# A change to a kernel

A Trainium2 kernel in Tile for eight cores. Each change is traced through the code before it is run; then its result is given, and at the end why.

## The inputs

From the reference program:

~~~python
D_MODEL = 1024
BATCH = 1
SEQ = 1024
DEPTH = 2
CHUNK = 64
Q_BLOCK = 128
A_HEADS = 8
A_HEAD_DIM = 64
A_WIDTH = A_HEADS * A_HEAD_DIM
IDX_HEADS = 8
IDX_DIM = 64
TOPK_MAX = 256
B_WIDTH = 512
B_GROUPS = 8
SHORT_CONV = 3
C_WIDTH = 512
POOL_WINDOWS = (2, 4, 8, 16)
C_GROUPS = len(POOL_WINDOWS)
C_GROUP_DIM = C_WIDTH // C_GROUPS
D_HEADS = 8
D_NOPE = 64
D_ROPE = 32
D_V = 64
Q_LORA = 384
KV_LORA = 256
ROPE_BASE = 10000.0
D_FF = 2816
FFN_CONV = 3
LN_EPS = 1e-5
RMS_EPS = 1e-6
DN_ALPHA = (2 * DEPTH) ** 0.25
DN_BETA = (8 * DEPTH) ** -0.25
NEG = -1e30
EVEN_SIZES = (A_WIDTH, A_WIDTH, A_WIDTH, IDX_HEADS * IDX_DIM, IDX_DIM, IDX_HEADS,
              B_WIDTH, B_WIDTH, B_WIDTH)
EVEN_IN = sum(EVEN_SIZES)
EVEN_OUT = A_WIDTH + B_WIDTH
ODD_SIZES = (C_WIDTH, Q_LORA, KV_LORA, D_ROPE)
ODD_IN = sum(ODD_SIZES)
ODD_OUT = C_WIDTH + D_HEADS * D_V
N_EVEN = (DEPTH + 1) // 2
N_ODD = DEPTH // 2
kernel_name = "hybrid_streaming_dsa_shortconv_pool_mla"
~~~

The reference program's inputs, by name, type and shape, before any split over the cores:

~~~text
x: bfloat16 [1, 1024, 1024]
c: bfloat16 [1, 1024]
ada_w: bfloat16 [2, 1024, 6144]
ada_b: bfloat16 [2, 6144]
ln_mix_g: bfloat16 [2, 1024]
ln_mix_b: bfloat16 [2, 1024]
ln_ffn_g: bfloat16 [2, 1024]
ln_ffn_b: bfloat16 [2, 1024]
ev_w_in: bfloat16 [1, 1024, 3656]
ev_conv_w: bfloat16 [1, 3, 512]
ev_w_out: bfloat16 [1, 1024, 1024]
od_w_in: bfloat16 [1, 1024, 1184]
pool_w: bfloat16 [1, 4, 128, 128]
pool_scale: bfloat16 [1, 512]
q_norm_g: bfloat16 [1, 384]
w_uq: bfloat16 [1, 384, 768]
kv_norm_g: bfloat16 [1, 256]
w_ukv: bfloat16 [1, 256, 1024]
od_w_out: bfloat16 [1, 1024, 1024]
ffn_w_up: bfloat16 [2, 1024, 5632]
ffn_conv_w: bfloat16 [2, 3, 5632]
ffn_w_down: bfloat16 [2, 2816, 1024]
~~~

## The kernel

This version passes the check below. Parts that the changes do not touch are left out, as marked.

~~~python
import numpy as np
import ml_dtypes
from concourse import mybir
import concourse.bass as bass
from concourse.replica_groups import get_cc_xor_peer_info
AF = mybir.ActivationFunctionType
OP = mybir.AluOpType
AX = mybir.AxisListType
BF = mybir.dt.bfloat16
F16 = mybir.dt.float16
F32 = mybir.dt.float32
I16 = mybir.dt.int16
G8 = [list(range(8))]
BF2, F162 = "bf16 over two banks", "fp16 over two banks"
ALL8 = ("core_a", "core_b", "hbm")
ALPHA = 4 ** 0.25
NEG = -1e30
LN_EPS = 1e-5
RMS_EPS = 1e-6
QS = 96 ** -0.5
def input_shard_spec():
    return {
        "c": (None, ALL8),
        "ada_w": (None, ALL8, None),
        "w_uq": (None, None, ALL8),
        "w_ukv": (None, None, ALL8),
    }
# ... lines 28 to 65 left out
def kernel(tc, ins, outs):
    nc = tc.nc
    V, A, P, T, SY = nc.vector, nc.scalar, nc.gpsimd, nc.tensor, nc.sync
    tabs = {n: nc.inline_tensor(a, name="tab_" + n) for n, a in _tables().items()}
    pid = nc.sync.partition_id()
    def tab(n):
        return tabs[n][bass.ds(pid, 1)].rearrange("o p ... -> (o p) ...")
    import contextlib
    es = contextlib.ExitStack()
    with es:
# ... lines 76 to 81 left out
        def phase(name):
            phs.close()
            ph[0] = phs.enter_context(tc.sbuf_pool(name=name, bufs=1, reuse_waits="tile"))
        def W(shape, name):
            return wp.tile([128] + shape, BF, name=name, tag="W", bufs=11)
        phase("m0")
        pp = es.enter_context(tc.psum_pool(name="pp", bufs=1))
        dp = es.enter_context(tc.tile_pool(name="dr", bufs=1, space=bass.MemoryType.DRAM))
        cnt = [0]
        def big(dt=F32):
            cnt[0] += 1
            if dt in (BF2, F162):
                return pp.tile([128, 2048], BF if dt == BF2 else F16, name=f"big{cnt[0]}", tag="big", bufs=3)
            return pp.tile([128, 1024], dt, name=f"big{cnt[0]}", tag="big", bufs=3)
        def sm(shape=(128, 512), dt=F32):
            cnt[0] += 1
            return pp.tile(list(shape), dt, name=f"sm{cnt[0]}", tag="sm", bufs=2)
        def ptile(shape, dt, name):
            return per.tile(shape, dt, name=name)
        def mtile(shape, dt, name):
            return ph[0].tile(shape, dt, name=name)
        def mt2(shape, dt, tag, bufs=2):
            cnt[0] += 1
            return ph[0].tile(shape, dt, name=f"{tag}{cnt[0]}", tag=tag, bufs=bufs)
        def wtile(shape, dt, tag, bufs=2):
            cnt[0] += 1
            return wk.tile(shape, dt, name=f"{tag}{cnt[0]}", tag=tag, bufs=bufs)
        gate_on = [None]
        def gated(inst):
            gate_on[0] = inst
        def load(dst, src):
            d = SY.dma_start(out=dst, in_=src)
            if gate_on[0] is not None:
                tc.add_manual_dep(d.ins, gate_on[0].ins.name, mybir.DependencyInfo(mybir.DependencyClass.Sync, mybir.DependencyReason.DATA), reason="pace prefetch")
                gate_on[0] = None
            return d
        class Group:
            def __init__(self, outs_):
                self.es = contextlib.ExitStack()
                self.cc = self.es.enter_context(tc.collective(replica_groups=G8, shared_outs=outs_, sems=len(outs_)))
                self.n = 0
            def send(self, out_ap, in_ap, pat, mode):
                r = self.cc.sems[self.n]
                self.n += 1
                inc = self.cc.remote_dma_broadcast_einops(out_ap, in_ap, remote_sem=r, **{mode: pat})
                self.cc.wait_inc(r, inc, acquire=[out_ap])
            def close(self):
                self.es.close()
        AG = ("R p f -> S p R f", "repeat")
# ... lines 131 to 140 left out
        P.dma_start(out=eyeb[:], in_=tabs["eye"][:])
# ... lines 142 to 144 left out
        SY.dma_start(out=x_t[:], in_=ins["x"][0][bass.ds(pid * 128, 128), :])
        x_h = wtile([2, 1024], BF, "row")
        SY.dma_start(out=x_h[:], in_=ins["x"][0][bass.ds(((pid + 7) % 8) * 128 + 126, 2), :])
        smA = ptile([96, 128], BF, "smA")
# ... lines 149 to 153 left out
        def load_small():
            for i, n in enumerate(("ln_mix_g", "ln_mix_b", "ln_ffn_g", "ln_ffn_b")):
                SY.dma_start(out=smB[16 * i:16 * i + 16], in_=ins[n].rearrange("l (b p) -> (l b) p", p=128))
            SY.dma_start(out=smB[64:68], in_=ins["pool_scale"].rearrange("l (b p) -> (l b) p", p=128))
            SY.dma_start(out=smB[68:71], in_=ins["q_norm_g"].rearrange("l (b p) -> (l b) p", p=128))
            SY.dma_start(out=smB[71:73], in_=ins["kv_norm_g"].rearrange("l (b p) -> (l b) p", p=128))
            SY.dma_start(out=smB[73:85], in_=ins["ev_conv_w"][0].rearrange("t (b p) -> (t b) p", p=128))
            for j in range(3):
                SY.dma_start(out=smB[85 + 12 * j:97 + 12 * j], in_=cw[:, bass.ds(fs_sy + 128 * j, 128)])
        wv = ins["ev_w_in"][0].rearrange("(k p) n -> p k n", p=128)
        wcols = {}
        def ld_win(a, b):
            t = W([8, b - a], f"win{a}")
            load(t[:], wv[:, :, a:b])
            wcols[a] = (t, b)
# ... lines 169 to 176 left out
        def ld_wout(src, name):
            sv_ = src.rearrange("(k p) n -> p k n", p=128)
            ts = []
            for hf in range(2):
                t = W([8, 512], f"{name}{hf}")
                load(t[:], sv_[:, :, hf * 512:(hf + 1) * 512])
                ts.append(t)
            return ts
        def wslice(k, col, ncol):
            a = max(c for c in wcols if c <= col)
            t, b = wcols[a]
            assert col + ncol <= b
            return t[:, k, col - a:col - a + ncol]
# ... lines 190 to 192 left out
        V.tensor_copy(cond[:, 0:1], cond32[:])
        V.tensor_tensor(out=cond[:, 1:2], in0=cond32[:], in1=cond[:, 0:1], op=OP.subtract)
        mp = sm((128, 16, 2))
        for b in range(16):
            T.matmul(mp[:, b, :], ada0[:, b * 128:(b + 1) * 128], cond[:], start=True, stop=True)
        mpart = mtile([128, 16], F32, "mpart")
        V.tensor_reduce(out=mpart[:], in_=mp[:], op=OP.add, axis=AX.X)
# ... lines 200 to 230 left out
        def keep_warm(n, w=None):
            d = big()
            for _ in range(n):
                T.matmul(d[0:(128 if w is None else 1), 0:512], eye[:] if w is None else w, eye[:].rearrange("p (o f) -> p o f", o=1).broadcast_to([128, 4, 128]), start=True, stop=True)
# ... lines 235 to 243 left out
        V.tensor_tensor(out=mod[:, 0:16], in0=mod[:, 0:16], in1=adab[:, 0:16], op=OP.add)
        V.tensor_scalar(out=mod[:, 8:16], in0=mod[:, 8:16], scalar1=1.0, scalar2=None, op0=OP.add)
# ... lines 246 to 253 left out
        for k in range(4):
            A.activation(h32[:, k, :], pxo(k), AF.Identity, bias=mod[:, k:k + 1], scale=mod[:, 8 + k:9 + k])
        for k in range(4, 8):
            V.tensor_scalar(out=h32[:, k, :], in0=pxo(k), scalar1=mod[:, 8 + k:9 + k], scalar2=mod[:, k:k + 1], op0=OP.mult, op1=OP.add)
        V.tensor_copy(hT0[:, 4:8, 2:130], h32[:, 4:8, :])
        A.activation(hT0[:, 0:4, 2:130], h32[:, 0:4, :], AF.Copy)
        for g in (1, 0):
            s4 = slice(4 * g, 4 * g + 4)
            V.tensor_tensor(out=hlo[:, s4, :], in0=h32[:, s4, :], in1=hT0[:, s4, 2:130], op=OP.subtract)
        xh = mtile([128, 8, 2], F32, "xh")
        A.activation(xh[:], pxh[:], AF.Copy)
        def evac(i, dst, src, scale=None):
            if i % 2 == 0:
                if scale is None:
                    A.activation(dst, src, AF.Copy)
                else:
                    A.activation(dst, src, AF.Copy, scale=scale)
            else:
                if scale is None:
                    V.tensor_copy(dst, src)
                else:
                    V.tensor_scalar(out=dst, in0=src, scalar1=scale, scalar2=None, op0=OP.mult)
        def projT(ps, col, ncol, n0=2, n1=130):
            for k in range(8):
                T.matmul(ps, wslice(k, col, ncol), hT0[:, k, n0:n1], start=(k == 0), stop=(k == 7))
        def projI(ps, col, ncol):
            for i, hx in enumerate((hT0[:, :, 2:130], hlo)):
                for k in range(8):
                    T.matmul(ps, wki[:, k, col:col + ncol], hx[:, k, :], start=(i + k == 0), stop=(i == 1 and k == 7))
# ... lines 283 to 285 left out
        A.activation(kimine[:, 0, :], pk[:], AF.Copy)
        kilo = V.tensor_tensor(out=kimine[:, 1, :], in0=pk[:], in1=kimine[:, 0, :], op=OP.subtract)
        g0.send(kiT_f, kimine[:].rearrange("p a f -> p (a f)"), *AG)
        gated(kilo)
# ... lines 290 to 306 left out
        A.activation(qiT[:, 0], pq4, AF.Copy)
        V.tensor_tensor(out=qiT[:, 1], in0=pq4, in1=qiT[:, 0], op=OP.subtract)
        pw = sm((128, 8))
        for i, hx in enumerate((hT0[:, :, 2:130], hlo)):
# ... lines 311 to 313 left out
        V.tensor_scalar(out=wi[:], in0=pw[:], scalar1=float(8 ** -0.5 * 64 ** -0.5), scalar2=None, op0=OP.mult)
# ... lines 315 to 320 left out
        for h in range(8):
            pr = big()
            po = 64 * (h % 2)
            for hf in range(2):
                r4 = slice(4 * hf, 4 * hf + 4)
                ps = pr[:, hf * 512:(hf + 1) * 512]
                qh, ql = qiT[po:po + 64, 0, h // 2, :], qiT[po:po + 64, 1, h // 2, :]
# ... lines 328 to 338 left out
        V.tensor_tensor(out=sc[:], in0=sc[:], in1=relp[1][:], op=OP.add)
# ... lines 340 to 357 left out
        V.tensor_scalar(out=srt[:], in0=scI, scalar1=31, scalar2=0x7FFFFFFF, op0=OP.arith_shift_right, op1=OP.bitwise_and)
        V.tensor_tensor(out=srt[:], in0=srt[:], in1=scI, op=OP.bitwise_xor)
# ... lines 360 to 372 left out
        def count4(it):
            A.activation(junk, key[:], AF.Sign, bias=thr3[:, 2:3], accum_out=cnt3[:, 2:3])
            for i in range(2):
                V.tensor_scalar(out=mb[:], in0=key[:], scalar1=thr3[:, i:i + 1], scalar2=0.0, op0=OP.is_ge, op1=OP.add, accum_out=cnt3[:, i:i + 1])
                if i == 0:
                    V.tensor_tensor(out=thr3b[:], in0=thr3[:], in1=addv[:, it, :], op=OP.add)
        def step4(it):
            V.scalar_tensor_tensor(out=cnt3[:], in0=cnt3[:], scalar=0.0, in1=needv[:], op0=OP.add, op1=OP.is_ge, accum_out=dig[:])
            V.scalar_tensor_tensor(out=thr3[:], in0=mulv[:, it, :], scalar=dig[:], in1=thr3b[:], op0=OP.mult, op1=OP.add)
        count4(0)
        A.activation(qT[:], pq_q[:].rearrange("p (b f) -> p b f", b=4), AF.Copy, scale=-0.125)
        step4(0)
        count4(1)
# ... lines 386 to 389 left out
        for j in range(4):
# ... lines 391 to 400 left out
            if j in (1, 2):
                A.activation(low[:, (j - 1) * 512:j * 512], low_src[:, (j - 1) * 512:j * 512], AF.Copy, bias=1.0)
            step4(1 + 2 * j)
            if j < 3:
# ... lines 405 to 424 left out
        V.tensor_reduce(out=mpart2[:], in_=mp2, op=OP.add, axis=AX.X)
# ... lines 426 to 428 left out
        V.tensor_scalar(out=thr[:], in0=thr3[:, 0:1], scalar1=admkey, scalar2=None, op0=OP.max)
        V.tensor_scalar(out=mb[:], in0=key[:], scalar1=thr[:], scalar2=0.0, op0=OP.is_gt, op1=OP.add, accum_out=ccnt[:, 0:1])
# ... lines 431 to 433 left out
        V.scalar_tensor_tensor(out=tie[:], in0=key[:], scalar=thr[:], in1=low[:], op0=OP.is_equal, op1=OP.mult)
        m8 = ptile([128, 8], F32, "m8")
        V.max(out=m8[:], in_=tie[:])
        V.tensor_scalar(out=ccnt[:, 0:1], in0=ccnt[:, 0:1], scalar1=-1.0, scalar2=256.0, op0=OP.mult, op1=OP.add)
        V.scalar_tensor_tensor(out=m8[:], in0=i8[:], scalar=ccnt[:, 0:1], in1=m8[:], op0=OP.is_equal, op1=OP.mult, accum_out=ccnt[:, 1:2])
        V.tensor_scalar(out=ccnt[:, 1:2], in0=ccnt[:, 1:2], scalar1=0.5, scalar2=None, op0=OP.max)
        V.tensor_scalar(out=mb[:], in0=key[:], scalar1=thr[:], scalar2=-NEG, op0=OP.is_le, op1=OP.mult)
        V.scalar_tensor_tensor(out=mb[:], in0=tie[:], scalar=ccnt[:, 1:2], in1=mb[:], op0=OP.is_lt, op1=OP.mult)
        upv = ins["ffn_w_up"].rearrange("l (k p) (a f) -> l p a k f", p=128, a=2)
        def load_fw(l, alloc):
            fw = {}
            for part in (1, 0):
                fw[part] = alloc([8, 384], f"fw{l}{part}")
                load(fw[part][:], upv[l][:, part, :, bass.ds(fs_sy, 384)])
            return fw
        def load_fd(l, alloc, b0=0, b1=22):
            fd = []
            dv = ins["ffn_w_down"][l].rearrange("(b p) n -> p b n", p=128)
            for b in range(b0, b1, 4):
                e = min(b1, b + 4)
                t = alloc([e - b, 1024], f"fd{l}{b}")
                load(t[:], dv[:, b:e])
                fd.append(t)
            return fd
        mod16 = ptile([128, 96], F16, "mod16")
        GB = {}
        def modulation():
            m2a = mtile([128, 4, 80], F32, "m2a")
            P.tensor_tensor(out=m2a[:], in0=mall2[:, 0:4, :], in1=mall2[:, 4:8, :], op=OP.add)
            P.tensor_tensor(out=m2a[:, 0:2, :], in0=m2a[:, 0:2, :], in1=m2a[:, 2:4, :], op=OP.add)
            gated(P.tensor_tensor(out=mod[:, 16:96], in0=m2a[:, 0, :], in1=m2a[:, 1, :], op=OP.add))
            fw = load_fw(0, W)
            fd = load_fd(0, W, 0, 20)
            P.tensor_tensor(out=mod[:, 16:96], in0=mod[:, 16:96], in1=adab[:, 16:96], op=OP.add)
            P.tensor_copy(mod16[:], mod[:])
            for i, (sc_c, sh_c, g_c, b_c) in enumerate(((32, 24, 0, 16), (56, 48, 32, 48), (80, 72, 8, 24))):
                gb = ptile([128, 16], F32, f"gb{i}")
                P.tensor_scalar(out=gb[:, 8:16], in0=mod[:, sc_c:sc_c + 8], scalar1=1.0, scalar2=None, op0=OP.add)
                P.tensor_tensor(out=gb[:, 0:8], in0=gb[:, 8:16], in1=sv[:, g_c:g_c + 8], op=OP.mult)
                P.tensor_tensor(out=gb[:, 8:16], in0=gb[:, 8:16], in1=sv[:, b_c:b_c + 8], op=OP.mult)
                P.tensor_tensor(out=gb[:, 8:16], in0=gb[:, 8:16], in1=mod[:, sh_c:sh_c + 8], op=OP.add)
                GB[i] = gb
            return fw, fd
        def gate_mm(i, h, pg):
            gc = (16, 40, 64, 88)[i]
            for k in range(4):
                c_ = gc + 4 * h + k
                T.matmul(pg[:, k * 128:(k + 1) * 128], mod16[:, c_:c_ + 1].broadcast_to([128, 128]), eye[:], start=True, stop=True)
        def gate_act(gate, h, pg):
            A.activation(gate[:, 512 * h:512 * h + 512], pg, AF.Identity, bias=1.0 / ALPHA, scale=1.0 / ALPHA)
        def gate_half(gate, i, h, pg):
            gate_mm(i, h, pg)
            gate_act(gate, h, pg)
        held = []
        def gate_tile():
            return wtile([128, 1024], F16, "gate", bufs=2)
        def make_gate(i):
            gate = gate_tile()
            for h in range(2):
                pg = big()[:, 0:512]
                gate_mm(i, h, pg)
                held.append((gate, h, pg))
            return gate
        def fold(E, t, gate, h=None, ks=None):
            ap = t[:] if ks is None else t[:, ks, :]
            n, w = ap.shape[1], ap.shape[2]
            g_ = gate[:] if h is None else gate[:, 512 * h:512 * h + 512]
            return E.tensor_tensor(out=ap.bitcast(F16), in0=ap, in1=g_.rearrange("p (o f) -> p o f", o=1).broadcast_to([128, n, w]), op=OP.mult)
        def half(ap):
            return [(ap, 0, 512)], ap
        def half2(t):
            return [(t[:, 512 * q:512 * q + 256], 256 * q, 256 * q + 256) for q in range(2)], t[:].rearrange("p (q f) -> p q f", q=2)[:, :, 0:256]
        def add_rows(ys, r, first, hfs=(0, 1)):
            for hf in hfs:
                for ap, c0, c1 in ys[hf][0]:
                    T.matmul(ap, eye[:], r[:, hf * 512 + c0:hf * 512 + c1], start=first, stop=False)
        py = sm()
        rsum = ptile([128, 16], F32, "rsum")
        def qk(h):
            po = 64 * (h % 2)
            pl = pls[h % 2]
            for hf in range(2):
                T.matmul(pl[:, hf * 512:(hf + 1) * 512], slI[:, h, :], negd[:, hf * 512:(hf + 1) * 512], start=True, stop=False)
            for hf in range(2):
                T.matmul(pl[:, hf * 512:(hf + 1) * 512], qT[po:po + 64, h // 2, :], kT[po:po + 64, 4 * hf:4 * hf + 4, h // 2, :], start=False, stop=True)
            return pl
        def soft(h, pl):
            lm = mt2([128, 1024], F32, "rel")
            mx = wtile([128, 1], F32, "mx")
            V.tensor_tensor_reduce(out=lm[:], in0=pl[:], in1=mb[:], scale=1.0, scalar=3e38, op0=OP.add, op1=OP.min, accum_out=mx[:])
            pe = relp[0][:].bitcast(F16)[:, h % 2 * 1024:h % 2 * 1024 + 1024]
            A.activation(pe[:], lm[:], AF.Exp, bias=mx[:], scale=-1.0, accum_out=rsum[:, h:h + 1])
            return pe
        def tr_(h, pe):
            pt = ptb
            for b in range(8):
                T.transpose(pt[:, b * 128:(b + 1) * 128], pe[:, b * 128:(b + 1) * 128], eye[:])
            pts = relp[1][:].bitcast(F16)[:, h % 2 * 1024:h % 2 * 1024 + 1024]
            V.tensor_copy(pts[:], pt[:])
            return pts
        def pv_(h, pts):
            for b in range(8):
                T.matmul(py[:, h * 64:(h + 1) * 64], pts[:, b * 128:(b + 1) * 128], vall[:, b, h * 64:(h + 1) * 64], start=(b == 0), stop=(b == 7))
        def out_proj(w, lhs, ys, first, last, hfs=(0, 1)):
            for hf in hfs:
                for ap, c0, c1 in ys[hf][0]:
                    for i, (kk, l) in enumerate(lhs):
                        T.matmul(ap, l, w[hf][:, kk, c0:c1], start=(first and i == 0), stop=(last and i == len(lhs) - 1))
        pls = [big(), big()]
        ptw = big()
        ptb = ptw[:].bitcast(F16)[:, 0:1024]
        for h in range(2):
            qk(h)
        for _ in range(12):
            T.matmul(ptw[0:1, 0:512], tok[:], eye[:].rearrange("p (o f) -> p o f", o=1).broadcast_to([128, 4, 128]), start=True, stop=True)
        pes, ptss = {}, {}
        for h in range(8):
            pes[h] = soft(h, pls[h % 2])
            if h >= 1:
                ptss[h - 1] = tr_(h - 1, pes[h - 1])
            if h < 6:
                qk(h + 2)
            if h >= 2:
                pv_(h - 2, ptss[h - 2])
            if h == 1:
                fw, fd = modulation()
                gate0 = wtile([128, 1024], F32, "lnt", bufs=1)
            if h in (1, 2):
                hf = h - 1
                gate_half(gate0, 0, hf, mp2t[:])
                fold(P, w_out[hf], gate0, hf, slice(4, 8))
                fold(P, w_out[hf], gate0, hf, slice(0, 4))
                w_out[hf] = w_out[hf][:].bitcast(F16)
        ya = mtile([128, 512], F16, "ya")
        yaT = mtile([128, 4, 128], F16, "yaT")
        def norm_y(h0, h1):
            n = h1 - h0
            V.reciprocal(rsum[:, 8 + h0:8 + h1], rsum[:, h0:h1])
            V.tensor_tensor(out=ya[:, 64 * h0:64 * h1].rearrange("p (h f) -> p h f", h=n), in0=py[:, 64 * h0:64 * h1].rearrange("p (h f) -> p h f", h=n), in1=rsum[:, 8 + h0:8 + h1].rearrange("p (h o) -> p h o", o=1).broadcast_to([128, n, 64]), op=OP.mult)
        def ya_tr(b0, b1):
            pt = big(F16)
            for b in range(b0, b1):
                T.transpose(pt[:, (b - b0) * 128:(b - b0 + 1) * 128], ya[:, b * 128:(b + 1) * 128], eye[:])
            V.tensor_copy(yaT[:, b0:b1], pt[:, 0:(b1 - b0) * 128].rearrange("p (b f) -> p b f", b=b1 - b0))
        norm_y(0, 6)
        ys = [half(sm()[:]), half(big()[:, 0:512])]
        yb_ = [(4 + j, ybT[:, j, :]) for j in range(4)]
        ya_ = [(b, yaT[:, b, :]) for b in range(4)]
        out_proj(w_out, yb_, ys, True, False, (0,))
        ya_tr(0, 3)
        ptss[7] = tr_(7, pes[7])
        pv_(6, ptss[6])
        out_proj(w_out, yb_, ys, True, False, (1,))
        pv_(7, ptss[7])
        norm_y(6, 8)
        out_proj(w_out, ya_[:3], ys, False, False, (0,))
        ya_tr(3, 4)
        add_rows(ys, x_t, False)
        out_proj(w_out, ya_[3:], ys, False, True, (0,))
        out_proj(w_out, ya_, ys, False, True, (1,))
        negh = ptile([128, 1], F32, "negh")
        V.memset(negh[:], -0.5)
        def ln_stats(ys, t=None):
            st = wtile([128, 4, 6], F32, "lnst")
            n = 4 if len(ys[1][0]) == 2 else 2
            i = 0
            for h in range(2):
                for ap, c0, c1 in ys[h][0]:
                    for c in range(0, c1 - c0, 1024 // n):
                        V.bn_stats(out=st[:, i, :], in_=ap[:, c:c + 1024 // n])
                        i += 1
                if t is not None:
                    th = t[:, 512 * h:512 * h + 512]
                    A.activation(th if n == 2 or h == 0 else th.rearrange("p (q f) -> p q f", q=2), ys[h][1], AF.Copy)
            mv = wtile([128, 2], F32, "lnmv")
            V.bn_aggr(out=mv[:], in_=st[:, 0:n, :])
            V.tensor_scalar(out=mv[:, 1:2], in0=mv[:, 1:2], scalar1=LN_EPS / ALPHA ** 2, scalar2=None, op0=OP.add)
            P.tensor_tensor(out=mv[:, 1:2], in0=mv[:, 1:2], in1=negh[:], op=OP.pow)
            return mv
        def norm_cols(t, mv, out_bf, c0, c1):
            V.tensor_scalar(out=out_bf[:, c0:c1], in0=t[:, c0:c1], scalar1=mv[:, 0:1], scalar2=mv[:, 1:2], op0=OP.subtract, op1=OP.mult)
        def lnorm_T(ys, n_bf, gb, hT):
            t, mv = lnorm(ys, None)
            pa, pc = (big(F16), big(F16)), (sm((128, 256), F16), sm((128, 256), F16))
            norm_cols(t, mv, n_bf, 0, 256)
            norm_cols(t, mv, n_bf, 256, 512)
            for ks in ((0, 1), (2, 3), (4, 5), (6, 7)):
                src = []
                for k in ks:
                    c = 128 * (k // 4)
                    p = (pc, pa)[k // 2 % 2][k % 2][:, c:c + 128]
                    T.transpose(p, n_bf[:, k * 128:(k + 1) * 128], eye[:])
                    src.append(p)
                k = ks[0]
                A.activation(hT[:, k, :], src[0], AF.Identity, bias=gb[:, 8 + k:9 + k], scale=gb[:, k:k + 1])
                k = ks[1]
                V.tensor_scalar(out=hT[:, k, :], in0=src[1], scalar1=gb[:, k:k + 1], scalar2=gb[:, 8 + k:9 + k], op0=OP.mult, op1=OP.add)
                if ks[0] == 2:
                    keep_warm(2)
                if ks[0] == 0:
                    norm_cols(t, mv, n_bf, 512, 1024)
            return t, mv
        def lnorm(ys, out_bf):
            t = wtile([128, 1024], F32, "lnt", bufs=1)
            mv = ln_stats(ys, t)
            while held:
                gate_act(*held.pop(0))
            for h in range(2 if out_bf is not None else 0):
                norm_cols(t, mv, out_bf, 512 * h, 512 * h + 512)
            return t, mv
        def rowvec(name, l):
            r = wtile([128, 1024], BF, "row", bufs=2)
            P.dma_start(out=r[:], in_=ins[name][l:l + 1, :].broadcast_to([128, 1024]))
            return r
        def rows(kind, l):
            return rowvec(f"ln_{kind}_g", l), rowvec(f"ln_{kind}_b", l)
        def new_resid(t, mv, g, b):
            am = wtile([128, 1], F32, "am")
            V.scalar_tensor_tensor(out=am[:], in0=mv[:, 0:1], scalar=-1.0, in1=mv[:, 1:2], op0=OP.mult, op1=OP.mult)
            first = A.activation(t[:], t[:], AF.Identity, scale=mv[:, 1:2], bias=am[:])
            V.tensor_tensor(out=t[:], in0=t[:], in1=g[:], op=OP.mult)
            A.activation(warm[:], am[:], AF.Silu)
            return first
        def split_hi(t):
            A.activation(rh[:], t[:], AF.Copy)
        def split_lo(t):
            P.tensor_tensor(out=rl[:], in0=t[:], in1=rh[:], op=OP.subtract)
        def add_resid(ys, hfs=(0, 1), rs=None):
            for hf in hfs:
                for r_ in rs or (rh, rl):
                    for ap, c0, c1 in ys[hf][0]:
                        T.matmul(ap, eye[:], r_[:, hf * 512 + c0:hf * 512 + c1], start=False, stop=False)
        def to_hT(n_bf, gb, hT):
            for g in range(2):
                pab = (big(F16), big(F16)) if g == 0 else (sm((128, 256), F16), sm((128, 256), F16))
                for i in range(4):
                    k = 4 * g + i
                    T.transpose(pab[i % 2][:, (i // 2) * 128:(i // 2 + 1) * 128], n_bf[:, k * 128:(k + 1) * 128], eye[:])
                for i in range(4):
                    k = 4 * g + i
                    src = pab[i % 2][:, (i // 2) * 128:(i // 2 + 1) * 128]
                    if i % 2 == 0:
                        A.activation(hT[:, k, :], src, AF.Identity, bias=gb[:, 8 + k:9 + k], scale=gb[:, k:k + 1])
                    else:
                        V.tensor_scalar(out=hT[:, k, :], in0=src, scalar1=gb[:, k:k + 1], scalar2=gb[:, 8 + k:9 + k], op0=OP.mult, op1=OP.add)
        def ffn(l, hT, fw, fd, gate, t, b_row, after_send, prefetch, prefetch2, pre_fw, pre_fd):
            hAll = [ph[0].tile([128, 8, 2, 128], F16, name=f"hAll{l}_{i}", tag=f"hAll{i}") for i in range(4)]
            actg = [ph[0].tile([128, 8, 128], F16, name=f"actg{l}_{j}", tag=f"actg{j}") for j in range(3)]
            hf_ = [t_[:].rearrange("p r k f -> p r (k f)") for t_ in hAll]
            g = Group(hf_ + [t_[:] for t_ in actg])
            for i in range(4):
                g.send(hf_[i], hT[:, 2 * i:2 * i + 2, :].rearrange("p k f -> p (k f)"), *AG)
            gated(after_send())
            fd = fd + load_fd(l, W, 20, 22)
            for i in (4, 5):
                fold(P, fd[i], gate)
            for i in range(4):
                fold(V, fd[i], gate)
            fd = [t_[:].bitcast(F16) for t_ in fd]
            split_hi(t)
            split_lo(t)
            keep_warm(3)
            ys = [half(sm()[:]), half(sm()[:])]
            add_rows(ys, b_row, True)
            fmm = [None]
            def up(pu, part, j, ks):
                for k in ks:
                    for hf in range(2):
                        m = T.matmul(pu[:, hf * 512:(hf + 1) * 512], fw[part][:, k, j * 128:(j + 1) * 128], hAll[k // 2][:, 4 * hf:4 * hf + 4, k % 2, :], start=(k == 0), stop=(k == 7))
                        if k == 4 and fmm[0] is None:
                            fmm[0] = m
            def conv(pu, part, j):
                base = 85 + 12 * j + 6 * l + part
                acc = ph[0].tile([128, 1024], F32, name=f"acc{l}{part}{j}", tag=f"acc{part}", bufs=2)
                if part == 1 and j == 0:
                    raw = ph[0].tile([128, 1024], F32, name=f"raw{l}", tag="sg", bufs=1)
                    A.activation(raw[:], pu[:], AF.Copy)
                    pu = raw
                A.activation(acc[:], pu[:], AF.Copy, scale=sv[:, base + 4:base + 5])
                V.scalar_tensor_tensor(out=acc[:, 1:1024], in0=pu[:, 0:1023], scalar=sv[:, base + 2:base + 3], in1=acc[:, 1:1024], op0=OP.mult, op1=OP.add)
                V.scalar_tensor_tensor(out=acc[:, 2:1024], in0=pu[:, 0:1022], scalar=sv[:, base:base + 1], in1=acc[:, 2:1024], op0=OP.mult, op1=OP.add)
                return acc
            def down(j):
                for hf in range(2):
                    for R in range(8 if j == 2 else 7):
                        blk = 3 * R + j if R < 7 else 21
                        T.matmul(ys[hf][1], actg[j][:, R, :], fd[blk // 4][:, blk % 4, hf * 512:(hf + 1) * 512], start=False, stop=(j == 2 and R == 7))
            pus = {}
            order = [(part, j) for j in range(3) for part in (1, 0)]
            for pj in order[:3]:
                pus[pj] = big()
            for q in range(4):
                for pj in order[:3]:
                    up(pus[pj], *pj, range(2 * q, 2 * q + 2))
            prefetch(fmm[0])
            add_resid(ys)
            accs = {}
            for i, pj in enumerate(order[:5]):
                if pj not in pus:
                    pus[pj] = big()
                    up(pus[pj], *pj, range(8))
                accs[pj] = conv(pus[pj], *pj)
                part, j = pj
                if part == 0:
                    act = ph[0].tile([128, 8, 128], F16, name=f"act{l}{j}", tag="act", bufs=2)
                    af = act[:].rearrange("p r f -> p (r f)")
                    sg = ph[0].tile([128, 1024], F32, name=f"sg{l}{j}", tag="sg", bufs=1)
                    A.activation(sg[:], accs[(1, j)][:], AF.Silu)
                    am_ = V.tensor_tensor(out=af, in0=sg[:], in1=accs[(0, j)][:], op=OP.mult)
                    g.send(actg[j][:], act[:], *A2A)
                    if j == 0:
                        pre_fw(am_)
            ph2 = [big(), big()]
            acc = ph[0].tile([128, 1024], F32, name=f"acc{l}last", tag="acc0", bufs=2)
            act = ph[0].tile([128, 8, 128], F16, name=f"act{l}2", tag="act", bufs=2)
            af = act[:].rearrange("p r f -> p (r f)")
            sg = ph[0].tile([128, 1024], F32, name=f"sg{l}2", tag="sg", bufs=1)
            base = 85 + 12 * 2 + 6 * l
            for hf in range(2):
                for k in range(8):
                    T.matmul(ph2[hf][:, 0:512], fw[0][:, k, 256:384], hAll[k // 2][:, 4 * hf:4 * hf + 4, k % 2, :], start=(k == 0), stop=(k == 7))
            down(0)
            down(1)
            for hf in range(2):
                pre_ = A.activation(acc[:, 512 * hf:512 * hf + 512], ph2[hf][:, 0:512], AF.Copy, scale=sv[:, base + 4:base + 5])
            pre_fd(pre_)
            A.activation(sg[:], accs[(1, 2)][:], AF.Silu)
            for hf in range(2):
                pu = ph2[hf]
                o = 512 * hf
                w = [sv[:, base + 2 * i:base + 2 * i + 1] for i in range(3)]
                V.scalar_tensor_tensor(out=acc[:, o + 1:o + 512], in0=pu[:, 0:511], scalar=w[1], in1=acc[:, o + 1:o + 512], op0=OP.mult, op1=OP.add)
                V.scalar_tensor_tensor(out=acc[:, o + 2:o + 512], in0=pu[:, 0:510], scalar=w[0], in1=acc[:, o + 2:o + 512], op0=OP.mult, op1=OP.add)
                if hf == 1:
                    V.scalar_tensor_tensor(out=acc[:, 512:513], in0=ph2[0][:, 511:512], scalar=w[1], in1=acc[:, 512:513], op0=OP.mult, op1=OP.add)
                    V.scalar_tensor_tensor(out=acc[:, 512:514], in0=ph2[0][:, 510:512], scalar=w[0], in1=acc[:, 512:514], op0=OP.mult, op1=OP.add)
                last = V.tensor_tensor(out=af[:, o:o + 512], in0=sg[:, o:o + 512], in1=acc[:, o:o + 512], op=OP.mult)
            prefetch2(last)
            g.send(actg[2][:], act[:], *A2A)
            keep_warm(2)
            down(2)
            g.close()
            return ys
# ... lines 777 to 781 left out
        rh = w2.tile([128, 1024], F16, name="rh")
        rl = w2.tile([128, 1024], F16, name="rl")
        def W2(shape, name):
            return w2.tile([128] + shape, BF, name=name, tag="W2", bufs=4)
# ... lines 786 to 811 left out
        def pre_fw(inst):
            gated(inst)
            M1["fw"] = load_fw(1, W2)
        def pre_fd(inst):
            gated(inst)
            M1["fd"] = load_fd(1, W2, 0, 4)
        rw = rows("mix", 0)
        def pre_m1b(inst):
            gated(inst)
            M1["o_out"] = ld_wout(ins["od_w_out"][0], "oout")
        gate = make_gate(1)
        keep_warm(3)
        t, mv = lnorm_T(ys, n_bf, GB[0], hT)
        ys = ffn(0, hT, fw, fd, gate, t, rw[1], lambda: new_resid(t, mv, *rw), pre_m1, pre_m1b, pre_fw, pre_fd)
        phase("m1")
        ocols, o_out = M1["ocols"], M1["o_out"]
# ... lines 828 to 830 left out
        keep_warm(5)
        t, mv = lnorm(ys, n_bf[:])
        to_hT(n_bf, GB[1], hT)
        def oproj(ps, c0, c1):
            for k in range(8):
                T.matmul(ps, hT[:, k, :], ocols[c0][:, k, :], start=(k == 0), stop=(k == 7))
        V.tensor_scalar(out=uq[:, :, 96:112], in0=uq[:, :, 80:96], scalar1=-1.0, scalar2=None, op0=OP.mult)
        V.tensor_copy(uq[:, :, 112:128], uq[:, :, 64:80])
        fold(V, o_out[0], gate, 0, slice(0, 4))
        lat = mtile([128, 768], F16, "lat")
        V.memset(lat[:, 640:704], 0.0)
# ... lines 842 to 854 left out
        uta = dp.tile([8, 16, 512], F16, name="uta")
# ... lines 856 to 858 left out
        def rms(i, ps, n):
            A.activation(sqj[:, 0:n], ps[:, 0:n], AF.Square, scale=n ** -0.5, accum_out=ssq[:, i:i + 1])
            P.tensor_scalar(out=ssq[:, 2 + i:3 + i], in0=ssq[:, i:i + 1], scalar1=RMS_EPS, scalar2=None, op0=OP.add)
            P.tensor_tensor(out=ssq[:, 2 + i:3 + i], in0=ssq[:, 2 + i:3 + i], in1=negh[:], op=OP.pow)
        def lat_out(blocks, pt):
            for i, b in enumerate(blocks):
                src = pt[:, i * 128:(i + 1) * 128]
                if b == 5:
                    V.tensor_copy(latT[:, 5, :], src)
                else:
                    V.tensor_scalar(out=latT[:, b, :], in0=src, scalar1=sv[:, 68 + b:69 + b], scalar2=None, op0=OP.mult)
# ... lines 870 to 872 left out
        V.tensor_tensor(out=kra[:], in0=krs[:], in1=krt[:, 0:32], op=OP.mult)
        V.tensor_tensor(out=krb[:, 0:16], in0=krs[:, 16:32], in1=krt[:, 32:48], op=OP.mult)
        V.tensor_tensor(out=krb[:, 16:32], in0=krs[:, 0:16], in1=krt[:, 48:64], op=OP.mult)
        V.tensor_tensor(out=lat[:, 704:736], in0=kra[:], in1=krb[:], op=OP.add)
        V.tensor_tensor(out=lat[:, 736:768], in0=kra[:], in1=krb[:], op=OP.add)
        V.tensor_scalar(out=lat[:, 384:640], in0=pkv[:, 0:256], scalar1=ssq[:, 2:3], scalar2=None, op0=OP.mult)
        pt = big(F16)
        for i, b in enumerate((5, 3, 4)):
            T.transpose(pt[:, i * 128:(i + 1) * 128], lat[:, b * 128:(b + 1) * 128], eye[:])
        A.activation(lat[:, 0:384], pql[:], AF.Copy, scale=ssq[:, 3:4])
        g_, b_ = rw
        am = wtile([128, 1], F32, "am")
        V.scalar_tensor_tensor(out=am[:], in0=mv[:, 0:1], scalar=-1.0, in1=mv[:, 1:2], op0=OP.mult, op1=OP.mult)
        A.activation(t[:], t[:], AF.Identity, scale=mv[:, 1:2], bias=am[:])
        A.activation(warm[:], warm[:], AF.Exp)
        lat_out((5, 3, 4), pt)
        fold(V, o_out[0], gate, 0, slice(4, 8))
        g1.send(kvA_f, latT[:, 3:6].rearrange("p k f -> p (k f)"), *AG)
        pt = big(F16)
        for b in range(3):
            T.transpose(pt[:, b * 128:(b + 1) * 128], lat[:, b * 128:(b + 1) * 128], eye[:])
        lat_out((0, 1, 2), pt)
        g1.send(qA_f, latT[:, 0:3].rearrange("p k f -> p (k f)"), *AG)
        fold(V, o_out[1], gate, 1)
        o_out = [o_[:].bitcast(F16) for o_ in o_out]
        P.tensor_tensor(out=t[:], in0=t[:], in1=g_[:], op=OP.mult)
        pu = sm()
        oproj(pu[:], 0, 512)
        u_bf = mtile([128, 512], F16, "u_bf")
        A.activation(u_bf[:], pu[:], AF.Copy)
        split_hi(t)
        utd = dp.tile([16, 512], F16, name="utd")
        P.dma_start(out=utd[:], in_=u_bf[112:128, :])
        g1.send(uta[:], utd[:], "R p f -> S R p f", "repeat")
        split_lo(t)
        utl = mtile([128, 512], F16, "utl")
        pkn = big()
        for hf in range(2):
            for k in range(2):
                pkn_mm = T.matmul(pkn[0:64, hf * 512:(hf + 1) * 512], ukv[:, k, 0:64], kvA[:, 4 * hf:4 * hf + 4, k, :], start=(k == 0), stop=(k == 1))
        SY.dma_start(out=utl[:], in_=uta[:].rearrange("r p f -> (r p) f"))
        kTd = kvA[:, :, 2, :]
        vd = mtile([128, 8, 64], F16, "vd")
        V.tensor_copy(kvA[0:64, 0:4, 2, :], pkn[0:64, 0:512].rearrange("p (r f) -> p r f", r=4))
        A.activation(kvA[0:64, 4:8, 2, :], pkn[0:64, 512:1024].rearrange("p (r f) -> p r f", r=4), AF.Copy)
        pqd = big()
        qTd = mtile([128, 1024], F16, "qTd")
        for hf in (0, 1):
            for k in range(3):
                T.matmul(pqd[:, hf * 512:(hf + 1) * 512], uq[:, k, :], qA[:, 4 * hf:4 * hf + 4, k, :], start=(k == 0), stop=(k == 2))
        pvd = sm()
        for r in range(8):
            for k in range(2):
                T.matmul(pvd[:, r * 64:(r + 1) * 64], kvA[:, r, k, :], ukv[:, k, 64:128], start=(k == 0), stop=(k == 1))
        for hf in (0, 1):
            V.tensor_tensor(out=qTd[:, hf * 512:(hf + 1) * 512], in0=pqd[:, hf * 512:(hf + 1) * 512], in1=qrt[:, hf * 512:(hf + 1) * 512], op=OP.mult)
        A.activation(vd[:], pvd[:].rearrange("p (r f) -> p r f", r=8), AF.Copy)
        fw, fd = M1["fw"], M1["fd"] + load_fd(1, W2, 4, 8) + load_fd(1, W, 8, 16)
        po_ = sm()
        po2 = [None]
        yd = mtile([128, 8, 64], F16, "yd")
        dsum = ptile([128, 16], F32, "dsum")
        def mqk(blocks):
            pl = big()
            for g, i in enumerate(blocks):
                n, o = 128 * (i + 1), 512 * g
                for h0 in range(0, n, 512):
                    h1 = min(n, h0 + 512)
                    last = h1 == n
                    T.matmul(pl[:, o + h0:o + h1], qTd[:, i * 128:(i + 1) * 128], kTd[:, h0 // 128:h1 // 128, :], start=True, stop=not last)
                    if last:
                        T.matmul(pl[:, o + n - 128:o + n], eye[:], dmask[:], start=False, stop=True)
            return pl
        def msoft(blocks, pl):
            pe = mt2([128, 1024], F16, "pe")
            mxs = []
            for g, i in enumerate(blocks):
                mx = wtile([128, 1], F32, "mx")
                V.tensor_reduce(out=mx[:], in_=pl[:, 512 * g:512 * g + 128 * (i + 1)], op=OP.max, axis=AX.X, negate=True)
                mxs.append(mx)
            o = 0
            for g, i in enumerate(blocks):
                n = 128 * (i + 1)
                A.activation(pe[:, o:o + n], pl[:, 512 * g:512 * g + n], AF.Exp, bias=mxs[g][:], accum_out=dsum[:, i:i + 1])
                o += n
            return pe
        def mtr(blocks, pe):
            c = sum(i + 1 for i in blocks)
            pt = big(F16)
            for b in range(c):
                T.transpose(pt[:, b * 128:(b + 1) * 128], pe[:, b * 128:(b + 1) * 128], eye[:])
            pts = mt2([128, 1024], F16, "pts")
            V.tensor_copy(pts[:, 0:c * 128], pt[:, 0:c * 128])
            return pts
        def mpv(blocks, pts):
            o = 0
            po = po_
            if 0 in blocks:
                po = po2[0] = big()
            for i in blocks:
                for b in range(i + 1):
                    T.matmul(po[:, i * 64:(i + 1) * 64], pts[:, (o + b) * 128:(o + b + 1) * 128], vd[:, b, :], start=(b == 0), stop=(b == i))
                o += i + 1
        mo = [(2,), (5,), (7,), (6,), (4,), (3,), (1, 0)]
        pl = mqk(mo[0])
        pes, ptss = {}, {}
        for n_ in range(9):
            if n_ < 7:
                pes[n_] = msoft(mo[n_], pl)
            if n_ < 6:
                pl = mqk(mo[n_ + 1])
            if 1 <= n_ < 8:
                ptss[n_ - 1] = mtr(mo[n_ - 1], pes[n_ - 1])
            if n_ >= 2:
                mpv(mo[n_ - 2], ptss[n_ - 2])
            if n_ == 2:
                pb = sm()
                for g in range(4):
                    gs = slice(g * 128, (g + 1) * 128)
                    T.matmul(pb[:, gs], u_bf[:, gs], band[:, g, :], start=True, stop=False)
                    T.matmul(pb[:, gs], utl[:, gs], halo[:, g, :], start=False, stop=True)
                pld = mtile([128, 4, 128], F16, "pld")
                A.activation(pld[:], pb[:].rearrange("p (g f) -> p g f", g=4), AF.Copy)
            if n_ == 3:
                pm = sm()
                for g in range(4):
                    T.matmul(pm[:, g * 128:(g + 1) * 128], plw[:, g, :], pld[:, g, :], start=True, stop=True)
                ycT = mtile([128, 4, 128], F16, "ycT")
                yc_ = [(g, ycT[:, g, :]) for g in range(4)]
            if n_ in (3, 4):
                for g in (2 * n_ - 6, 2 * n_ - 5):
                    A.activation(ycT[:, g, :], pm[:, g * 128:(g + 1) * 128], AF.Copy, scale=sv[:, 64 + g:65 + g])
            if n_ == 5:
                ys = [half(sm()[:]), None]
                out_proj(o_out, yc_, ys, True, False, (0,))
            if n_ == 6:
                add_rows(ys, b_, False, (0,))
            if n_ == 7:
                add_resid(ys, (0,), (rh,))
            if n_ == 8:
                add_resid(ys, (0,), (rl,))
                ys[1] = half(big()[:, 0:512])
                out_proj(o_out, yc_, ys, True, False, (1,))
                add_rows(ys, b_, False, (1,))
                add_resid(ys, (1,))
        V.reciprocal(dsum[:, 8:16], dsum[:, 0:8])
        for po, r0, r1 in ((po_, 2, 8), (po2[0], 0, 2)):
            V.tensor_tensor(out=yd[:, r0:r1], in0=po[:, 64 * r0:64 * r1].rearrange("p (r f) -> p r f", f=64), in1=dsum[:, 8 + r0:8 + r1].rearrange("p (r o) -> p r o", o=1).broadcast_to([128, r1 - r0, 64]), op=OP.mult)
        g1.send(ydg[:], yd[:], *A2A)
        g1.close()
        ydf = ydg[:].rearrange("p r f -> p (r f)")
        ydT = mtile([128, 4, 128], F16, "ydT")
        for b in (0, 2):
            pt = big(F16)
            for c in range(2):
                T.transpose(pt[:, c * 128:(c + 1) * 128], ydf[:, (b + c) * 128:(b + c + 1) * 128], eye[:])
            src = pt[:, 0:256].rearrange("p (b f) -> p b f", b=2)
            if b == 0:
                gated(V.tensor_copy(ydT[:, 0:2], src))
            else:
                A.activation(ydT[:, 2:4], src, AF.Copy)
        fd = fd + load_fd(1, W, 16, 20)
        out_proj(o_out, [(4 + b, ydT[:, b, :]) for b in range(4)], ys, False, True)
        rw = rows("mix", 1)
        gate = make_gate(3)
        keep_warm(2)
        t, mv = lnorm_T(ys, n_bf, GB[2], hT)
        oall = [W([8, 512], f"oall{h}") for h in range(2)]
        def after1():
            return new_resid(t, mv, *rw)
        fin_rows = []
        def final_rows(inst):
            fin_rows.extend([rowvec("ln_ffn_g", 1), rowvec("ln_ffn_b", 1)])
            for o in oall:
                P.memset(o[:], 0.0)
        phase("f1")
        ys = ffn(1, hT, fw, fd, gate, t, rw[1], after1, final_rows, *[lambda i: None] * 3)
        mv = ln_stats(ys)
        gF, bF = fin_rows
        nm = wtile([128, 1], F32, "nm")
        V.scalar_tensor_tensor(out=nm[:], in0=mv[:, 0:1], scalar=-1.0, in1=mv[:, 1:2], op0=OP.mult, op1=OP.mult)
        fin = n_bf[:].bitcast(BF)
        nrm = hT[:].rearrange("p k f -> p (k f)")
        for h in range(2):
            hs = slice(512 * h, 512 * h + 512)
            A.activation(nrm[:, hs], ys[h][1], AF.Identity, scale=mv[:, 1:2], bias=nm[:])
            V.tensor_tensor(out=nrm[:, hs], in0=nrm[:, hs], in1=gF[:, hs], op=OP.mult)
            V.tensor_tensor(out=fin[:, hs], in0=nrm[:, hs], in1=bF[:, hs], op=OP.add)
        oT = outs[0][0].rearrange("(r p) f -> p r f", p=128)
        with tc.collective(replica_groups=G8, shared_outs=[o[:] for o in oall], sems=2) as cc:
            for arm in tc.SwitchCoreId([mybir.EngineType.Pool]):
                me = arm.logical % 8
                if me == 0:
                    cc.wait_entry_barrier(synchronizes=[o[:] for o in oall])
                    n = sum(bin(get_cc_xor_peer_info(arm.logical ^ r, r, node_id_4=arm.node_id_4).peer_dma_mask).count("1") for r in range(1, 8))
                    for h in range(2):
                        cc.wait_inc(cc.sems[h], n, acquire=[oall[h][:]])
                else:
                    to = get_cc_xor_peer_info(arm.logical, me, node_id_4=arm.node_id_4)
                    for h in range(2):
                        cc.remote_dma(oall[h][:, me, :], fin[:, 512 * h:512 * h + 512], remote_sem=cc.sems[h], pid=to.peer_pid, routing_id=to.peer_routing_id, dma_engine_mask=to.peer_dma_mask)
        for h in range(2):
            hs = slice(512 * h, 512 * h + 512)
            SY.dma_start(out=oT[:, 0, hs], in_=fin[:, hs])
        for h in range(2):
            hs = slice(512 * h, 512 * h + 512)
            SY.dma_start(out=oT[:, 1:8, hs], in_=oall[h][:, 1:8, :])
        phs.close()
~~~

## The check

Each version is built for the chip and then run in the instruction-level simulator with its race detector on. The run must end, and the outputs must be finite and agree with the reference within bounds. A version can fail by a data race, a semaphore race, a deadlock, NaN or inf, wrong values, a read of memory that it has not written, or a refusal by the build. The simulator fills memory that was never written with NaN and refuses most reads of bytes that still belong to an earlier tile. Tile gives a tile its slot at its first write; tiles of one tag take their slots in the order in which the code first writes them, while other ready work may be reordered; a deadlock over slots is found when the kernel is built. The race detector takes semaphore waits and drains, with what follows from them, as order. Queue order serves between TensorE's matmuls and transposes, except in the row-tile case below; on another engine it does not order a compute instruction's write after an earlier compute instruction's read, whatever the distance. It also counts as data races, when nothing orders them, two engines on one PSUM bank and 32-partition quadrant, reads included; two matmuls from different row tiles of one tiling mode into one bank and quadrant; and two Pool instructions in which different Q7 cores both read or both write the same 16 partitions, the cores being counted from each operand's start partition. A wait on an engine's compute instruction covers its earlier compute instructions. Most reads of SBUF or PSUM bytes last written under another tensor's name are refused, padding included.

## Change 1, to the kernel above

~~~diff
--- before.py
+++ after.py
@@ -607,8 +607,7 @@
                     A.activation(th if n == 2 or h == 0 else th.rearrange("p (q f) -> p q f", q=2), ys[h][1], AF.Copy)
             mv = wtile([128, 2], F32, "lnmv")
             V.bn_aggr(out=mv[:], in_=st[:, 0:n, :])
-            V.tensor_scalar(out=mv[:, 1:2], in0=mv[:, 1:2], scalar1=LN_EPS / ALPHA ** 2, scalar2=None, op0=OP.add)
-            P.tensor_tensor(out=mv[:, 1:2], in0=mv[:, 1:2], in1=negh[:], op=OP.pow)
+            P.scalar_tensor_tensor(out=mv[:, 1:2], in0=mv[:, 1:2], scalar=LN_EPS / ALPHA ** 2, in1=negh[:], op0=OP.add, op1=OP.pow)
             return mv
         def norm_cols(t, mv, out_bf, c0, c1):
             V.tensor_scalar(out=out_bf[:, c0:c1], in0=t[:, c0:c1], scalar1=mv[:, 0:1], scalar2=mv[:, 1:2], op0=OP.subtract, op1=OP.mult)
~~~

### Trace

1. The diff has one hunk, in `ln_stats`. The removed pair is `V.tensor_scalar(... scalar1=LN_EPS / ALPHA ** 2, ... op0=OP.add)` and `P.tensor_tensor(... in1=negh[:], op=OP.pow)`. The added line is one `P.scalar_tensor_tensor(out=mv[:, 1:2], in0=mv[:, 1:2], scalar=LN_EPS / ALPHA ** 2, in1=negh[:], op0=OP.add, op1=OP.pow)`. It touches the two-column `mv` tile (tag "lnmv", bufs 2) and the persistent [128, 1] `negh`. No PSUM, semaphore, tag or tile size changes.

2. Is the arithmetic the same? The form used elsewhere is `(in0 op0 scalar) op1 in1`. In `V.scalar_tensor_tensor(out=am[:], in0=mv[:, 0:1], scalar=-1.0, in1=mv[:, 1:2], op0=OP.mult, op1=OP.mult)` order cannot be told. In `step4`, `in0=mulv[:, it, :], scalar=dig[:], in1=thr3b[:], op0=OP.mult, op1=OP.add` gives mulv*dig + thr3b, which fixes it. The new line therefore gives (var + eps) ** (-0.5). ALPHA**2 is 2, so eps is 5e-6. With var nonnegative the base is positive and the power finite. Values agree with the old pair.

3. Who writes the bytes read? `V.bn_aggr(out=mv[:], in_=st[:, 0:n, :])` writes both columns, and `V.memset(negh[:], -0.5)` stands just before `ln_stats` is defined and ahead of every call. Both are written under their own names, so nothing unwritten is read.

4. Does any order go with the removed Vector instruction? It stood between `bn_aggr` and the Pool power. Now Pool depends on `bn_aggr` directly. Tile tracks the write of `mv` and the read by Pool and emits the wait across engines. The readers, `norm_cols` on Vector, `new_resid` on Scalar and Vector, and the last `A.activation(nrm[:, hs], ...)`, wait on the Pool write as before. The calls are after `out_proj` for layer 0, after each `ffn` and after the second `out_proj`, four in all, alternating two "lnmv" slots; the allocation order is unchanged.

5. Do the Q7 cores collide? `mv` and `negh` both start at partition 0 and span 128 partitions, so core k handles 16k to 16k+15 for both inputs and the output. Nearby Pool work, such as `rowvec` DMAs and `split_lo`, uses other tiles. The in-place element is read and written by the same core in one instruction, as in the removed `tensor_tensor`. That is no conflict.

6. Memory legality: both inputs and the output are SBUF fp32, with no PSUM operand, so the rule that GpSimd cannot reach PSUM is met. Shapes are [128, 1] on all three, and the scalar is an immediate.

7. Is the instruction form itself legal on Pool? Printed Pool arithmetic is `tensor_tensor`, `tensor_scalar`, `tensor_copy` and `memset`. Every printed `scalar_tensor_tensor` is on V, among them those of `step4`, `tie`, `m8`, `am`, `conv`. The Trainium skill's "GPSIMD Engine Reference" lists its built-in kernels as software entries found by opcode and speaks of `tensor_tensor`, `iota`, `memset` and `tensor_copy`; it does not say that a scalar-tensor-tensor form exists there. An opcode without an entry for that engine cannot be built.

8. Does the code give positive evidence either way? `rms` needs precisely this fused shape on Pool: `P.tensor_scalar(... scalar1=RMS_EPS ... op0=OP.add)` followed by `P.tensor_tensor(... in1=negh[:], op=OP.pow)`. Two Pool instructions are issued back to back on one [128, 1] value where one fused form would serve. `modulation` likewise runs `P.tensor_tensor` mult and then `P.tensor_tensor` add on gb. Those splits fit a form that Pool lacks, although they do not prove it. Pow itself is accepted on Pool for `tensor_tensor`, so only the fused opcode is in doubt.

9. Weighing: values, written bytes, ordering, slots and core partition mapping all hold. The one open place is the engine for `P.scalar_tensor_tensor`, a form that no printed line issues on Pool and that the split pairs in `rms` appear to avoid. A refusal there would come at build time, ahead of any run. The forecast is that the build refuses this instruction on Pool; should it be accepted, the riskiest access is Pool's read of `mv` straight after `bn_aggr`, which the tracked dependency closes.

Verdict before the run: the build refuses it (chance of passing: 37 in 100).

### Result

The version was refused by the build.

~~~text
ValueError: I-1307: Engine Pool is invalid for TensorScalarPtr instruction. Must be DVE. A scalar_tensor_tensor runs only on the Vector engine (DVE), and the compiler refuses the program. Use nc.vector.scalar_tensor_tensor
~~~

## Trying a fix

Step 7 found this fault. In I-1307, "Engine Pool" is the `P.` of the new `P.scalar_tensor_tensor` line in `ln_stats`, and "Must be DVE" excludes that form there. The repair keeps epsilon and power on Pool, in the two forms that `rms` issues.

~~~diff
--- before.py
+++ after.py
@@ -608,5 +608,6 @@
             mv = wtile([128, 2], F32, "lnmv")
             V.bn_aggr(out=mv[:], in_=st[:, 0:n, :])
-            P.scalar_tensor_tensor(out=mv[:, 1:2], in0=mv[:, 1:2], scalar=LN_EPS / ALPHA ** 2, in1=negh[:], op0=OP.add, op1=OP.pow)
+            P.tensor_scalar(out=mv[:, 1:2], in0=mv[:, 1:2], scalar1=LN_EPS / ALPHA ** 2, scalar2=None, op0=OP.add)
+            P.tensor_tensor(out=mv[:, 1:2], in0=mv[:, 1:2], in1=negh[:], op=OP.pow)
             return mv
         def norm_cols(t, mv, out_bf, c0, c1):
~~~

Both forms already build on Pool in `rms`, and the power receives the same variance plus 5e-6. The Vector add stays removed, so Pool follows `bn_aggr` directly. The new risk is Pool's second read of `mv` after its first write: Tile tracks it, and both instructions start at partition 0, so the same cores serve the same partitions. No tile or slot is added. Only a second, hidden refusal or a changed schedule leaves doubt. Chance of passing: 96 in 100.

The patched version passed the check.

The run confirms that the build takes both Pool forms in `ln_stats` and that the outputs stay within bounds; the patched version was not run on a chip. The patch cures the fault. It keeps the change's move of the epsilon from Vector to Pool but gives up the fusion: two instructions again follow `bn_aggr`, as before the change. No other place needs mending, since every other printed `scalar_tensor_tensor` is on `V`.

## Why change 1 failed

The deciding rule comes from the message: a scalar_tensor_tensor runs only on the Vector engine, whatever its operands, shapes and operators. Before the change these lines were safe because the add was a `V.tensor_scalar` and the power a `P.tensor_tensor`, each a form that its engine has.

On a chip. The build refuses this version, so no program exists and nothing reaches a chip.

The trace in hindsight. The forecast was right, and by the real cause. Step 7 decided it: every printed `scalar_tensor_tensor` is on `V`, and no printed Pool line uses the form. Its grounds were partly a guess, which the message settles. Its last sentence rests on too little: how a Q7 core finds the entry of an opcode at run time does not by itself decide what the build refuses. Step 8 argued from the split pair in `rms`, which it admitted is no proof; the patched version shows only that this split pair is accepted in `ln_stats` too.

Recounted: ALPHA is 4 ** 0.25, so ALPHA ** 2 is 2 and eps is 5e-6, as step 2 has it; the four calls of `ln_stats` in step 4 also hold, two through `lnorm_T`, one through `lnorm` and one direct. Step 8 is wrong about `modulation`: its mult by `sv[:, b_c:b_c + 8]` and add of `mod[:, sh_c:sh_c + 8]` both take a [128, 8] tensor as second operand, so one `scalar_tensor_tensor`, whose `scalar` is an immediate or one value per partition, could not replace them on any engine, and that split says nothing about Pool. The list of readers in step 4 is incomplete: the Vector lines that write `nm` and the second `am` also read `mv`, as does the `A.activation` that follows that `am`. These slips do not change the verdict.

To carry over. When a change fuses two operations into one instruction, or moves an instruction to another engine, check that the engine has that instruction form, not only that it accepts each operator; `scalar_tensor_tensor` is Vector only, though Pool takes `tensor_tensor` with pow.
